# Expert loop handshakes: one starting credit on the gate, product and output-copy semaphores, with the waits renumbered

A Trainium2 kernel in raw Bass, reviewed for correctness before it was run.

## The reference

~~~python
import math
import jax
import jax.numpy as jnp
from jax import lax
import numpy as np
D_MODEL = 1024
BATCH = 1
SEQ = 256
DEPTH = 2
MEM_LEN = 256
ROPE_THETA = 500000.0
ROPE_FRAC = 4
LN_EPS = 1e-5
NEG_INF = -1e30
DEEPNORM_ALPHA = (2 * DEPTH) ** 0.25
DEEPNORM_BETA = (8 * DEPTH) ** -0.25
A_HEADS = 4
A_QK_DIM = D_MODEL // 32
A_V_DIM = 2 * A_QK_DIM
A_QBLK = 128
B_HEADS = 6
B_HEAD_DIM = D_MODEL // 16
B_GROUPS = ((128, 1), (512, 4), (2048, 16))
C_HEADS = 4
C_K_DIM = 3 * D_MODEL // 64
C_V_DIM = 3 * D_MODEL // 32
C_GATE_RANK = 16
C_GATE_TAU = 16.0
C_CHUNK = 16
IN_SPLITS = (
    A_HEADS * 2 * A_QK_DIM, A_HEADS * 2 * A_QK_DIM, A_HEADS * A_V_DIM,
    B_HEADS * B_HEAD_DIM, B_HEADS * B_HEAD_DIM, B_HEADS * B_HEAD_DIM,
    C_HEADS * C_K_DIM, C_HEADS * C_K_DIM, C_HEADS * C_V_DIM, C_HEADS * C_V_DIM,
    C_GATE_RANK,
)
IN_BOUNDS = tuple(int(c) for c in np.cumsum((0,) + IN_SPLITS))
IN_COLS = IN_BOUNDS[-1]
VALUE_SLOTS = (2, 5, 8)
XA_HEADS = 4
XA_HEAD_DIM = D_MODEL // XA_HEADS
F_DENSE = ((8 * D_MODEL // 3 + 127) // 128) * 128
N_EXPERTS = 8
TOP_K = 2
F_MOE = 7 * D_MODEL // 2
N_DENSE = (DEPTH + 1) // 2
N_MOE = DEPTH // 2
kernel_name = 'hybrid_diff_dilated_gla_deepnorm_moe'
def layer_norm(x, g, b):
    xf = x.astype(jnp.float32)
    mu = xf.mean(-1, keepdims=True)
    var = jnp.square(xf - mu).mean(-1, keepdims=True)
    return ((xf - mu) * lax.rsqrt(var + LN_EPS) * g + b).astype(x.dtype)
def rms_norm(x, g):
    xf = x.astype(jnp.float32)
    return (xf * lax.rsqrt(jnp.mean(xf * xf, -1, keepdims=True) + LN_EPS) * g).astype(x.dtype)
def apply_partial_rope(x, positions):
    rot = x.shape[-1] // ROPE_FRAC
    inv_freq = ROPE_THETA ** (-jnp.arange(0, rot, 2, dtype=jnp.float32) / rot)
    ang = positions.astype(jnp.float32)[..., None] * inv_freq
    bshape = ang.shape[:2] + (1,) * (x.ndim - 3) + ang.shape[-1:]
    cos = jnp.cos(ang).reshape(bshape).astype(x.dtype)
    sin = jnp.sin(ang).reshape(bshape).astype(x.dtype)
    x1, x2, xp = x[..., :rot // 2], x[..., rot // 2:rot], x[..., rot:]
    return jnp.concatenate([x1 * cos - x2 * sin, x2 * cos + x1 * sin, xp], axis=-1)
def diff_attention(q, k, v, lam, lam_init, norm_g):
    bsz, seq, heads, _, dqk = q.shape
    nqb = seq // A_QBLK
    scale = dqk ** -0.5
    q_blocks = q.reshape(bsz, nqb, A_QBLK, heads, 2, dqk).transpose(1, 0, 2, 3, 4, 5)
    starts = jnp.arange(nqb, dtype=jnp.int32) * A_QBLK
    kpos = jnp.arange(seq, dtype=jnp.int32)
    def one_block(args):
        qb, start = args
        s = jnp.einsum('bqhmd,bkhmd->bhmqk', qb, k, preferred_element_type=jnp.float32) * scale
        qpos = start + jnp.arange(A_QBLK, dtype=jnp.int32)
        causal = kpos[None, :] <= qpos[:, None]
        p = jax.nn.softmax(jnp.where(causal, s, NEG_INF), axis=-1)
        a = p[:, :, 0] - lam * p[:, :, 1]
        return jnp.einsum('bhqk,bkhd->bqhd', a.astype(v.dtype), v)
    o = lax.map(one_block, (q_blocks, starts))
    o = o.transpose(1, 0, 2, 3, 4).reshape(bsz, seq, heads, v.shape[-1])
    return rms_norm(o, norm_g) * (1.0 - lam_init)
def dilated_group(q, k, v, window, dilation):
    bsz, seq, heads, dh = q.shape
    span = window // dilation
    sub_len = seq // dilation
    nb = -(-sub_len // span)
    pad = nb * span - sub_len
    def to_blocks(t):
        t = t.reshape(bsz, sub_len, dilation, heads, dh).transpose(0, 2, 3, 1, 4)
        t = jnp.pad(t, ((0, 0), (0, 0), (0, 0), (0, pad), (0, 0)))
        return t.reshape(bsz, dilation, heads, nb, span, dh)
    def with_prev(t):
        prev = jnp.pad(t, ((0, 0), (0, 0), (0, 0), (1, 0), (0, 0), (0, 0)))[:, :, :, :-1]
        return jnp.concatenate([prev, t], axis=4)
    qb = to_blocks(q)
    kk = with_prev(to_blocks(k))
    vv = with_prev(to_blocks(v))
    s = jnp.einsum('brhnqd,brhnkd->brhnqk', qb, kk, preferred_element_type=jnp.float32) * dh ** -0.5
    qi = jnp.arange(span)[:, None]
    ki = jnp.arange(2 * span)[None, :]
    dist = qi + span - ki
    band = (dist >= 0) & (dist <= span)
    has_prev = (jnp.arange(nb) > 0)[:, None, None] | (ki >= span)[None]
    valid = band[None] & has_prev
    s = jnp.where(valid, s, NEG_INF)
    m = s.max(-1, keepdims=True)
    p = jnp.exp(s - m)
    l = p.sum(-1, keepdims=True)
    o = jnp.einsum('brhnqk,brhnkd->brhnqd', (p / l).astype(v.dtype), vv)
    lse = (m + jnp.log(l))[..., 0]
    def from_blocks(t):
        t = t.reshape((bsz, dilation, heads, nb * span) + t.shape[5:])[:, :, :, :sub_len]
        t = jnp.moveaxis(t, 3, 1)
        return t.reshape((bsz, seq, heads) + t.shape[4:])
    return from_blocks(o), from_blocks(lse)
def dilated_attention(q, k, v):
    outs, lses = zip(*[dilated_group(q, k, v, w, r) for (w, r) in B_GROUPS])
    wts = jax.nn.softmax(jnp.stack(lses, axis=0), axis=0)
    return jnp.einsum('gbsh,gbshd->bshd', wts.astype(q.dtype), jnp.stack(outs, axis=0))
def gla_chunked(q, k, v, log_a):
    bsz, seq, heads, dk = q.shape
    dv = v.shape[-1]
    n = seq // C_CHUNK
    def to_chunks(t):
        return t.astype(jnp.float32).reshape(bsz, n, C_CHUNK, heads, t.shape[-1]).transpose(0, 3, 1, 2, 4)
    q, k, v, log_a = map(to_chunks, (q, k, v, log_a))
    q = q * dk ** -0.5
    b = jnp.cumsum(log_a, axis=3)
    causal = jnp.tril(jnp.ones((C_CHUNK, C_CHUNK), dtype=bool))
    diff = b[:, :, :, :, None, :] - b[:, :, :, None, :, :]
    decay = jnp.exp(jnp.where(causal[:, :, None], diff, NEG_INF))
    scores = jnp.einsum('bhnid,bhnjd,bhnijd->bhnij', q, k, decay)
    o_intra = jnp.einsum('bhnij,bhnjv->bhniv', scores, v)
    b_last = b[:, :, :, -1]
    u = jnp.einsum('bhncd,bhncv->bhndv', k * jnp.exp(b_last[:, :, :, None] - b), v)
    def step(state, inp):
        g, u_n = inp
        return jnp.exp(g)[..., None] * state + u_n, state
    init = jnp.zeros((bsz, heads, dk, dv), jnp.float32)
    _, s_prev = lax.scan(step, init, (jnp.moveaxis(b_last, 2, 0), jnp.moveaxis(u, 2, 0)))
    s_prev = jnp.moveaxis(s_prev, 0, 2)
    o_inter = jnp.einsum('bhncd,bhndv->bhncv', q * jnp.exp(b), s_prev)
    return (o_intra + o_inter).transpose(0, 2, 3, 1, 4).reshape(bsz, seq, heads, dv)
def hybrid_mixer(x, positions, w_in, lam_q1, lam_k1, lam_q2, lam_k2, lam_init,
                 diff_g, gla_wa2, gla_ba, gla_g, w_out):
    bsz, seq, _ = x.shape
    h = x @ w_in
    qa, ka, va, qb, kb, vb, qc, kc, vc, gc, rc = jnp.split(h, IN_BOUNDS[1:-1], axis=-1)
    qa = apply_partial_rope(qa.reshape(bsz, seq, A_HEADS, 2, A_QK_DIM), positions)
    ka = apply_partial_rope(ka.reshape(bsz, seq, A_HEADS, 2, A_QK_DIM), positions)
    va = va.reshape(bsz, seq, A_HEADS, A_V_DIM)
    f32 = jnp.float32
    lam = (jnp.exp(jnp.sum(lam_q1.astype(f32) * lam_k1.astype(f32)))
           - jnp.exp(jnp.sum(lam_q2.astype(f32) * lam_k2.astype(f32))) + lam_init)
    oa = diff_attention(qa, ka, va, lam, lam_init, diff_g)
    qb = apply_partial_rope(qb.reshape(bsz, seq, B_HEADS, B_HEAD_DIM), positions)
    kb = apply_partial_rope(kb.reshape(bsz, seq, B_HEADS, B_HEAD_DIM), positions)
    vb = vb.reshape(bsz, seq, B_HEADS, B_HEAD_DIM)
    ob = dilated_attention(qb, kb, vb)
    log_a = jax.nn.log_sigmoid((rc @ gla_wa2 + gla_ba).astype(f32)) / C_GATE_TAU
    oc = gla_chunked(qc.reshape(bsz, seq, C_HEADS, C_K_DIM), kc.reshape(bsz, seq, C_HEADS, C_K_DIM),
                     vc.reshape(bsz, seq, C_HEADS, C_V_DIM), log_a.reshape(bsz, seq, C_HEADS, C_K_DIM))
    oc = rms_norm(oc, gla_g).astype(x.dtype) * jax.nn.silu(gc.reshape(bsz, seq, C_HEADS, C_V_DIM))
    o = jnp.concatenate([oa.reshape(bsz, seq, -1), ob.reshape(bsz, seq, -1),
                         oc.reshape(bsz, seq, -1)], axis=-1)
    return o @ w_out
def memory_cross_attention(x, mem, wq, wkv, wo):
    bsz, seq, _ = x.shape
    q = (x @ wq).reshape(bsz, seq, XA_HEADS, XA_HEAD_DIM)
    k, v = jnp.split(mem @ wkv, 2, axis=-1)
    k = k.reshape(bsz, mem.shape[1], XA_HEADS, XA_HEAD_DIM)
    v = v.reshape(bsz, mem.shape[1], XA_HEADS, XA_HEAD_DIM)
    s = jnp.einsum('bqhd,bkhd->bhqk', q, k, preferred_element_type=jnp.float32) * XA_HEAD_DIM ** -0.5
    p = jax.nn.softmax(s, axis=-1)
    o = jnp.einsum('bhqk,bkhd->bqhd', p.astype(v.dtype), v).reshape(bsz, seq, D_MODEL)
    return o @ wo
def swiglu(x, w13, w2):
    gate, up = jnp.split(x @ w13, 2, axis=-1)
    return (jax.nn.silu(gate) * up) @ w2
def moe_swiglu(x, router, w13, w2):
    logits = (x @ router).astype(jnp.float32)
    top_vals, top_idx = lax.top_k(logits, TOP_K)
    top_w = jax.nn.softmax(top_vals, axis=-1)
    gates = jnp.einsum('bsk,bske->bse', top_w, jax.nn.one_hot(top_idx, N_EXPERTS, dtype=jnp.float32))
    out = jnp.zeros_like(x)
    for e in range(N_EXPERTS):
        out = out + gates[..., e:e + 1].astype(x.dtype) * swiglu(x, w13[e], w2[e])
    return out
def setup_inputs(seed: int = 0) -> dict:
    key = jax.random.key(seed)
    ks = jax.random.split(key, 28)
    def nrm(k, shape, scale):
        return jax.random.normal(k, shape, jnp.float32) * scale
    def gain(k, shape):
        return 1.0 + 0.02 * jax.random.normal(k, shape, jnp.float32)
    def bias(k, shape):
        return 0.02 * jax.random.normal(k, shape, jnp.float32)
    col_scale = np.ones((IN_COLS,), np.float32)
    for slot in VALUE_SLOTS:
        col_scale[IN_BOUNDS[slot]:IN_BOUNDS[slot + 1]] = DEEPNORM_BETA
    offset = jax.random.randint(ks[2], (BATCH, 1), 0, 4096, dtype=jnp.int32)
    positions = (offset + jnp.arange(SEQ, dtype=jnp.int32)[None, :]).astype(jnp.int32)
    ds = D_MODEL ** -0.5
    return {
        'x': nrm(ks[0], (BATCH, SEQ, D_MODEL), 1.0),
        'mem': nrm(ks[1], (BATCH, MEM_LEN, D_MODEL), 1.0),
        'positions': positions,
        'w_in': nrm(ks[3], (DEPTH, D_MODEL, IN_COLS), ds) * jnp.asarray(col_scale),
        'lam_q1': nrm(ks[4], (DEPTH, A_QK_DIM), 0.1),
        'lam_k1': nrm(ks[5], (DEPTH, A_QK_DIM), 0.1),
        'lam_q2': nrm(ks[6], (DEPTH, A_QK_DIM), 0.1),
        'lam_k2': nrm(ks[7], (DEPTH, A_QK_DIM), 0.1),
        'diff_norm_g': gain(ks[8], (DEPTH, A_V_DIM)),
        'gla_wa2': nrm(ks[9], (DEPTH, C_GATE_RANK, C_HEADS * C_K_DIM), C_GATE_RANK ** -0.5),
        'gla_ba': nrm(ks[10], (DEPTH, C_HEADS * C_K_DIM), 0.1),
        'gla_norm_g': gain(ks[11], (DEPTH, C_V_DIM)),
        'w_out': nrm(ks[12], (DEPTH, D_MODEL, D_MODEL), ds * DEEPNORM_BETA),
        'ln_mix_g': gain(ks[13], (DEPTH, D_MODEL)),
        'ln_mix_b': bias(ks[14], (DEPTH, D_MODEL)),
        'xa_wq': nrm(ks[15], (DEPTH, D_MODEL, D_MODEL), ds),
        'xa_wkv': jnp.concatenate([nrm(ks[16], (DEPTH, D_MODEL, D_MODEL), ds),
                                   nrm(ks[17], (DEPTH, D_MODEL, D_MODEL), ds * DEEPNORM_BETA)], axis=-1),
        'xa_wo': nrm(ks[18], (DEPTH, D_MODEL, D_MODEL), ds * DEEPNORM_BETA),
        'ln_xa_g': gain(ks[19], (DEPTH, D_MODEL)),
        'ln_xa_b': bias(ks[20], (DEPTH, D_MODEL)),
        'ffd_w13': nrm(ks[21], (N_DENSE, D_MODEL, 2 * F_DENSE), ds * DEEPNORM_BETA),
        'ffd_w2': nrm(ks[22], (N_DENSE, F_DENSE, D_MODEL), F_DENSE ** -0.5 * DEEPNORM_BETA),
        'moe_router': nrm(ks[23], (N_MOE, D_MODEL, N_EXPERTS), ds),
        'moe_w13': nrm(ks[24], (N_MOE, N_EXPERTS, D_MODEL, 2 * F_MOE), ds * DEEPNORM_BETA),
        'moe_w2': nrm(ks[25], (N_MOE, N_EXPERTS, F_MOE, D_MODEL), F_MOE ** -0.5 * DEEPNORM_BETA),
        'ln_ffn_g': gain(ks[26], (DEPTH, D_MODEL)),
        'ln_ffn_b': bias(ks[27], (DEPTH, D_MODEL)),
    }
def reference(x, mem, positions, w_in, lam_q1, lam_k1, lam_q2, lam_k2, diff_norm_g, gla_wa2, gla_ba,
              gla_norm_g, w_out, ln_mix_g, ln_mix_b, xa_wq, xa_wkv, xa_wo, ln_xa_g, ln_xa_b,
              ffd_w13, ffd_w2, moe_router, moe_w13, moe_w2, ln_ffn_g, ln_ffn_b):
    for l in range(DEPTH):
        lam_init = 0.8 - 0.6 * math.exp(-0.3 * l)
        mix = hybrid_mixer(x, positions, w_in[l], lam_q1[l], lam_k1[l], lam_q2[l], lam_k2[l], lam_init,
                           diff_norm_g[l], gla_wa2[l], gla_ba[l], gla_norm_g[l], w_out[l])
        x = layer_norm(DEEPNORM_ALPHA * x + mix, ln_mix_g[l], ln_mix_b[l])
        xa = memory_cross_attention(x, mem, xa_wq[l], xa_wkv[l], xa_wo[l])
        x = layer_norm(DEEPNORM_ALPHA * x + xa, ln_xa_g[l], ln_xa_b[l])
        if l % 2 == 0:
            f = swiglu(x, ffd_w13[l // 2], ffd_w2[l // 2])
        else:
            f = moe_swiglu(x, moe_router[l // 2], moe_w13[l // 2], moe_w2[l // 2])
        x = layer_norm(DEEPNORM_ALPHA * x + f, ln_ffn_g[l], ln_ffn_b[l])
    return x
_drawn_inputs = setup_inputs
def setup_inputs(seed=0):
    import zlib
    import numpy as np
    out = dict(_drawn_inputs(seed))
    spreads = {}
    factors = {'lam_q1': 5.85,
     'lam_k1': 2.85,
     'lam_q2': 8.0,
     'lam_k2': 4.877,
     'diff_norm_g': 23.648,
     'gla_wa2': 2.9,
     'gla_ba': 7.247,
     'gla_norm_g': 21.625}
    for name, (base, spread) in spreads.items():
        noise = np.random.default_rng([zlib.crc32(name.encode()), seed]).standard_normal(out[name].shape)
        drawn = base * np.exp(spread * noise) if base else spread * noise
        out[name] = jnp.asarray(drawn.astype(out[name].dtype))
    for name, factor in factors.items():
        out[name] = (out[name] * factor).astype(out[name].dtype)
    return out
~~~

## The kernel before

This version passed the check below.

Parts that the change does not touch are left out, as marked.

~~~python
import math
from contextlib import ExitStack
import numpy as np
import concourse.bass as bass
from concourse import mybir
F32 = mybir.dt.float32
I32 = mybir.dt.int32
ALU = mybir.AluOpType
ACT = mybir.ActivationFunctionType
AX = mybir.AxisListType.X
P = 128
D = 1024
S = 256
T = S // P
KC = D // P
N = 512
DEPTH = 2
ALPHA = (2 * DEPTH) ** 0.25
EPS = 1e-5
NEG = -1e30
THETA = 500000.0
AH, AQ, AV = 4, 32, 64
BH, BD = 6, 64
CH, CK, CV, CR = 4, 48, 96, 16
TAU = 16.0
XH, XD = 4, 256
A_Q, A_K, A_VAL = 0, 256, 512
B_Q, B_K, B_VAL = 768, 1152, 1536
C_Q, C_K, C_VAL, C_G, C_RANK = 1920, 2112, 2304, 2688, 3072
IN_COLS = 3088
F_DENSE = 2816
NE, F_MOE = 8, 3584
EXTRA = 3
ROPE = 8
DENSE_SLOTS = 3
MOE_SLOTS = 7
IN_P, KV_P, OUT_P, Q_P, O_P = 6, 4, 2, 2, 2
MIX_PANELS = IN_P + KV_P + OUT_P + Q_P + O_P
FFN_CHUNKS = -(-F_DENSE // N)
# ... lines 40 to 42 left out
DENSE_PANELS = L1 + MIX_PANELS
MOE_PAIRS = F_MOE // N
ITEM_PANELS = 3 * MOE_PAIRS
UNITS = 7
LEVELS = 7
GSTEPS = LEVELS + 2
MAGIC = 1.5 * 2.0 ** 23
# ... lines 50 to 74 left out
def bass_decoder(nc, a, out):
    ctx = ExitStack()
    with ctx:
        def sb(name, shape, dt=F32):
            return ctx.enter_context(nc.sbuf_tensor(name, shape, dt))
        def sem(name):
            return ctx.enter_context(nc.semaphore(name))
# ... lines 82 to 163 left out
        ps = ctx.enter_context(nc.psum_tensor("ps", [P, 8, N], F32))
# ... lines 165 to 207 left out
        sel_ready, gsel_ready = sem("sel_ready"), sem("gsel_ready")
        g_ready, g_taken = sem("g_ready"), sem("g_taken")
        u_ready, he_ready = sem("u_ready"), sem("he_ready")
        misc_ready = [sem(f"misc_ready{b}") for b in range(2)]
        misc_taken = [sem(f"misc_taken{b}") for b in range(2)]
        y_ready, y_act, y_dve = sem("y_ready"), sem("y_act"), sem("y_dve")
        acc_init = sem("acc_init")
        out_done = sem("out_done")
# ... lines 216 to 218 left out
        CONSTS = 15
        TURN = {"mem": 0, "x0": 1}
# ... lines 221 to 246 left out
        def _(sp):
# ... lines 248 to 272 left out
            def item_panel(i, j, e, first):
                if j < 2 * MOE_PAIRS:
                    src = a["moe_w13"][0, e].rearrange("(c p) n -> p c n", p=P)[
                        :, :, (j % 2) * F_MOE + j // 2 * N:(j % 2) * F_MOE + j // 2 * N + N]
                else:
                    r = 4 * (j - 2 * MOE_PAIRS)
                    src = a["moe_w2"][0, e].rearrange("(c p) n -> p c n", p=P)[:, r:r + 4, :]
                if not first:
# ... lines 281 to 314 left out
        def _(act):
# ... lines 316 to 338 left out
            def take(l, n, t, dst, signal):
# ... lines 340 to 344 left out
                signal_count[signal.name] += 1
                act.sem_inc(acc_taken[b], 1)
            signal_count = {h_act.name: 0, kv_act.name: 0, q_act.name: 0}
            def turn(m, dst):
# ... lines 349 to 357 left out
            for l in range(DEPTH):
# ... lines 359 to 387 left out
                for u in range(UNITS + 1):
                    if u < UNITS:
                        U = UNITS * l + u
# ... lines 391 to 403 left out
                            if c1 > 2:
                                done(ins)
                        if c1 == 6:
                            ins = act.copy(pT[:, 2:6, :], ps[:, 3, :].rearrange("p (c s) -> p c s", c=4))
                        ins.then_inc(turn_taken, 1)
                act.wait_ge(dec_diff, l + 1)
                done(act.activation(dec, dec, ACT.Abs))
                act.activation(dec, dec, ACT.Exp, scale=-1.0).then_inc(dec_exp, 1)
                act.wait_ge(gla_out, l + 1)
                done(act.activation(zz[:, 0:2, :], ps[:, 2:4, 0:CH * CV], ACT.Square))
                act.activation(h[:, :, C_G:C_RANK], h[:, :, C_G:C_RANK], ACT.Silu).then_inc(gla_square, 1)
                turn(TURN["mix", l], xT)
                turn(TURN["x1", l], xT)
                for n in range(Q_P):
                    take(l, IN_P + KV_P + OUT_P + n, 0, q_tok[:, 0, n * N:(n + 1) * N], q_act)
                turn(TURN["q", l], xT)
                for t in range(T):
                    X = T * l + t
                    act.wait_ge(xmax_ready, X + 1)
                    for i in range(XH):
                        ins = act.activation(s4[:, t, i, :], ps[:, 4 + i, 0:S], ACT.Exp, bias=nmax[:, t, i:i + 1],
                                             scale=XD ** -0.5, accum_out=sums[:, 4 * t + i:4 * t + i + 1])
                    ins.then_inc(xp_ready, 1)
                    act.wait_ge(xturn_ready, X + 1)
                    done(act.copy(pT[:, 0:4, :], ps[:, 2, :].rearrange("p (c s) -> p c s", c=4)))
                    act.copy(pT[:, 4:8, :], ps[:, 3, :].rearrange("p (c s) -> p c s", c=4)).then_inc(xturn_taken, 1)
                turn(TURN["xa", l], xT)
                turn(TURN["x2", l], xT)
                if l == 0:
                    for n in range(FFN_CHUNKS + 1):
                        if n < FFN_CHUNKS:
                            w = min(N, F_DENSE - n * N)
                            for t in range(T):
                                u = acc_use(l, MIX_PANELS + 2 * n)
                                act.wait_ge(acc_ready[t], u // 2 + 1)
                                if n >= 1:
                                    act.wait_ge(hg_ready, 2 * (n - 1) + t + 1)
                                act.activation(sg[:, t, 0:w], ps[:, t, 0:w], ACT.Silu).then_inc(silu_ready, 1)
                                act.wait_ge(silu_ready, 2 * n + t + 1)
                                act.sem_inc(acc_taken[t], 1)
                        if n >= 1:
                            m = n - 1
                            c = min(4, F_DENSE // P - 4 * m)
                            act.wait_ge(hT_psum[0], m + 1)
                            act.copy(hT[:, 4 * m:4 * m + c, 0:P],
                                     ps[:, 4 + 2 * (m % 2), 0:c * P].rearrange("p (c s) -> p c s", c=c))\
                                .then_inc(hT_sb[0], 1)
                    turn(TURN["x3", l], xT)
            act.wait_ge(gate_diff, 1)
            act.activation(rmx[:, 2, :], rmx[:, 2, :], ACT.Exp).then_inc(gate_exp, 1)
            def misc(j, i, dst, groups):
                q = 2 + j
                b, uses = q % 2, q // 2
                act.wait_ge(misc_ready[b], (uses + 1) if j < 0 else 7 * i + (uses + 1))
                act.copy(dst, ps[:, 6 + b, 0:groups * P].rearrange("p (c s) -> p c s", c=groups))\
                    .then_inc(misc_taken[b], 1)
            def gather_taken(i, j):
                for g in range(2):
                    misc(j + g, i, xe[:, 4 * g:4 * g + 4, :], 4)
            gather_taken(0, -2)
            act.wait_ge(table_ready, 1)
            n_items = act.value_load(table_i[0:1, 0:1], min_val=NE, max_val=NE + EXTRA)
            with act.Fori(0, n_items) as i:
                for n in range(MOE_PAIRS):
                    act.wait_ge(g_ready, MOE_PAIRS * i + (n + 1))
                    if n >= 2:
                        act.wait_ge(he_ready, MOE_PAIRS * i + (n - 1))
                    act.activation(sge[:, n % 2, :], ps[:, 2 * (n % 2), :], ACT.Silu).then_inc(g_taken, 1)
                    if n >= 2:
                        misc(n - 2, i, heT[:, 4 * (n - 2):4 * (n - 1), :], 4)
                misc(5, i, heT[:, 20:24, :], 4)
                gather_taken(i, 6)
                misc(8, i, heT[:, 24:28, :], 4)
                misc(9, i, gselT.rearrange("p (c s) -> p c s", c=2), 2)
                act.wait_ge(y_ready, i + 1)
                act.copy(y[:, 0:N], ps[:, 4, :]).then_inc(y_act, 1)
        @block.vector
        def _(dve):
            step = [0]
            def done(ins):
                step[0] += 1
                ins.then_inc(vstep, 1)
                dve.wait_ge(vstep, step[0])
            signal_count = {h_dve.name: 0, kv_dve.name: 0, q_dve.name: 0}
            def take(l, n, t, dst, signal):
                u = acc_use(l, n)
                b = 2 * (u % 2) + t
                dve.wait_ge(acc_ready[b], u // 2 + 1)
                dve.tensor_copy(dst, ps[:, b, :]).then_inc(signal, 1)
                signal_count[signal.name] += 1
                dve.wait_ge(signal, signal_count[signal.name])
                dve.sem_inc(acc_taken[b], 1)
            def turn(m, dst):
                for b in (1, 3):
                    t, g = divmod(b, 2)
                    dve.wait_ge(tp_ready[b], m + 1)
                    dve.tensor_copy(dst[:, 4 * g:4 * g + 4, t * P:(t + 1) * P],
                                    ps[:, 4 + b, :].rearrange("p (c s) -> p c s", c=4)).then_inc(tp_taken[b], 1)
            def norm_of(k, n, width):
                done(dve.tensor_scalar(var[:, 0:n], var[:, 0:n], 1.0 / width, EPS, ALU.mult, ALU.add))
                dve.sem_inc(var_ready, 1)
                dve.wait_ge(rstd_ready, k + 1)
            def layer_norm(k, xx):
                for t in range(T):
                    for g in range(2):
                        ins = dve.bn_stats(stats[:, t, g, :], xx[:, t, g * N:(g + 1) * N])
                done(ins)
                for t in range(T):
                    ins = dve.bn_aggr(mv[:, t, :], stats[:, t, :, :])
                done(ins)
                done(dve.tensor_scalar(var[:, 0:T], mv[:, :, 1], EPS, None, ALU.add))
                dve.sem_inc(var_ready, 1)
                l, s = divmod(k, 3)
                dve.wait_ge(rstd_ready, 5 * l + 3 + s)
                for t in range(T):
                    ins = dve.tensor_scalar(xx[:, t, :], xx[:, t, :], mv[:, t, 0:1], rstd[:, t:t + 1],
                                            ALU.subtract, ALU.mult)
                done(ins)
                dve.wait_ge(ln_in, 32 * (k + 1))
                for op, n in ((ALU.mult, 0), (ALU.add, 1)):
                    ins = dve.tensor_tensor(xx, xx, ln_gb[:, n, :].unsqueeze(1).to_broadcast([P, T, D]), op)
                    done(ins)
                dve.sem_inc(ln_done, 1)
            def residual(l, n0, xx):
                for n in range(2):
                    for t in range(T):
                        u = acc_use(l, n0 + n)
# ... lines 531 to 533 left out
                        done(dve.scalar_tensor_tensor(xs, xs, ALPHA, ps[:, b, :], ALU.mult, ALU.add))
                        dve.sem_inc(acc_taken[b], 1)
            turn(TURN["mem"], memT)
            turn(TURN["x0"], xT)
# ... lines 538 to 549 left out
            done(dve.tensor_scalar(angr[:, 1, :, :], angr[:, 1, :, :], math.pi / 2, None, ALU.add))
            dve.sem_inc(angles, 1)
            def rope(base, heads, width, pairs, stride):
                v = h[:, :, base:base + heads * width].rearrange("p t (h k) -> p t h k", k=width)
# ... lines 554 to 565 left out
            for l in range(DEPTH):
# ... lines 567 to 572 left out
                rope(B_Q, 2 * BH, BD, BD // 8, 1)
                dve.sem_inc(rope_done, 1)
                take(l, IN_P, 1, o_tok[:, 1, 0:N], kv_dve)
                lv = lamv[:, l, :, :].rearrange("p (m two) k -> p m two k", two=2)
                done(dve.tensor_tensor(lamp[:, :, :], lv[:, :, 0, :], lv[:, :, 1, :], ALU.mult))
                done(dve.tensor_reduce(lams[:, 0:2], lamp[:, :, :], AX, ALU.add))
                dve.sem_inc(lam_dots, 1)
                done(dve.tensor_scalar(g_a[:, l, :], g_a[:, l, :], 1.0 - lam_init, None, ALU.mult))
                take(l, IN_P + 1, 1, o_tok[:, 1, N:D], kv_dve)
# ... lines 582 to 586 left out
                done(dve.scalar_tensor_tensor(zz[:, 1, :], zz[:, 0, :], -1.0, zz[:, 0, :], ALU.mult, ALU.max))
                dve.sem_inc(z_abs, 1)
                take(l, IN_P + 3, 1, v_mem[:, 1, N:D], kv_dve)
                done(dve.tensor_scalar(zz[:, 0, :], zz[:, 0, :], 0.0, 1.0 / TAU, ALU.min, ALU.mult))
# ... lines 591 to 606 left out
                def masked_max(u):
                    U = UNITS * l + u
# ... lines 609 to 619 left out
                    done(ins)
                    dve.sem_inc(score_taken, 1)
                    if u < 4:
                        w = P * (u % 2 + 1)
                        done(dve.tensor_reduce(nmax[:, u % 2, :], s4[:, u % 2, :, 0:w], AX, ALU.max, negate=True))
                    else:
# ... lines 626 to 628 left out
                        done(ins)
                    dve.sem_inc(max_ready, 1)
                def difference(u):
                    dve.wait_ge(probs_ready, UNITS * l + u + 1)
# ... lines 633 to 646 left out
                for u in range(UNITS):
# ... lines 648 to 651 left out
                    if u == 4:
                        dve.wait_ge(pv_done, UNITS * l + 4)
                        dve.wait_ge(tp_ready[3], TURN["k", l] + 1)
                        done(dve.tensor_copy(o_tok[:, :, 0:S], ps[:, 0, :].rearrange("p (t n) -> p t n", t=T)))
                        dve.sem_inc(oa_taken, 1)
                hv = [P, T, AH, AV]
                sq = zz[:, 0:2, 0:S].rearrange("p t (h k) -> p t h k", h=AH)
# ... lines 659 to 692 left out
                done(dve.tensor_copy(d7[:, :, 1, :], bc[:, :, 1, :]))
                dve.sem_inc(dec_diff, 1)
                dve.wait_ge(dec_exp, l + 1)
                def products(s):
# ... lines 697 to 702 left out
                def combine(s):
# ... lines 704 to 712 left out
                    done(ins)
                    dve.sem_inc(level_taken, 1)
                products(1)
                for s in range(GSTEPS):
# ... lines 717 to 728 left out
                done(dve.tensor_tensor(o_tok[:, :, S + BH * BD:D], o_tok[:, :, S + BH * BD:D], h[:, :, C_G:C_RANK], ALU.mult))
                dve.sem_inc(mixed, 1)
                turn(TURN["mix", l], xT)
                residual(l, IN_P + KV_P, x)
# ... lines 733 to 737 left out
                def cross_max(t):
                    dve.wait_ge(xs_ready, T * l + t + 1)
                    done(dve.tensor_reduce(nmax[:, t, :], ps[:, 4:8, 0:S], AX, ALU.max, negate=True))
                    done(dve.tensor_scalar(nmax[:, t, :], nmax[:, t, :], XD ** -0.5, None, ALU.mult))
                    dve.sem_inc(xmax_ready, 1)
                cross_max(0)
                for t in range(T):
# ... lines 745 to 754 left out
                    done(ins)
                    dve.sem_inc(xo_taken, 1)
                turn(TURN["xa", l], xT)
                residual(l, IN_P + KV_P + OUT_P + Q_P, x)
                layer_norm(3 * l + 1, x[:, :, :])
                turn(TURN["x2", l], xT)
                if l == 0:
                    for n in range(FFN_CHUNKS + 1):
                        if n < FFN_CHUNKS:
                            w = min(N, F_DENSE - n * N)
                            for t in range(T):
# ... lines 766 to 772 left out
                                dve.wait_ge(hg_ready, 2 * n + t + 1)
                                dve.sem_inc(acc_taken[2 + t], 1)
                        if n >= 1:
                            m = n - 1
# ... lines 777 to 784 left out
                            xs = x[:, t, n * N:(n + 1) * N]
                            ins = dve.scalar_tensor_tensor(xs, xs, ALPHA, ps[:, 4 + 2 * t + n, :], ALU.mult, ALU.add)
                    done(ins)
                    layer_norm(3 * l + 2, x[:, :, :])
                    turn(TURN["x3", l], xT)
            dve.tensor_scalar(acc, x[:, :, :], ALPHA, None, ALU.mult).then_inc(acc_init, 1)
            dve.wait_ge(logit_psum, 1)
            full = [P, T, NE]
            def over(v):
                return v.unsqueeze(2).to_broadcast(full)
            done(dve.tensor_copy(lg[:, 0], ps[:, 4, 0:T * NE].rearrange("p (t e) -> p t e", t=T)))
            for c in range(2):
                done(dve.tensor_reduce(rmx[:, c, :], lg[:, c], AX, ALU.max))
                done(dve.tensor_tensor(rtmp[:, :, :], lg[:, c], over(rmx[:, c, :]), ALU.is_equal))
                done(dve.tensor_tensor(rtmp[:, :, :], rtmp[:, :, :], desc.unsqueeze(1).to_broadcast(full), ALU.mult))
                done(dve.tensor_reduce(rmx[:, 3, :], rtmp[:, :, :], AX, ALU.max))
                done(dve.tensor_tensor(oh[:, c], rtmp[:, :, :], over(rmx[:, 3, :]), ALU.is_equal))
                if c == 0:
                    done(dve.tensor_scalar(rtmp[:, :, :], oh[:, 0], -3e38, None, ALU.mult))
                    done(dve.tensor_tensor(lg[:, 1], rtmp[:, :, :], lg[:, 0], ALU.add))
            done(dve.tensor_tensor(chosen[:, :, :], oh[:, 0], oh[:, 1], ALU.add))
            dve.sem_inc(chosen_ready, 1)
            done(dve.tensor_tensor(rmx[:, 2, :], rmx[:, 1, :], rmx[:, 0, :], ALU.subtract))
            dve.sem_inc(gate_diff, 1)
            dve.wait_ge(gate_exp, 1)
            done(dve.tensor_scalar(rmx[:, 3, :], rmx[:, 2, :], 1.0, None, ALU.add))
            done(dve.reciprocal(rmx[:, 0, :], rmx[:, 3, :]))
            done(dve.tensor_tensor(rmx[:, 1, :], rmx[:, 0, :], rmx[:, 2, :], ALU.mult))
            done(dve.memset(gates[:, :, :], 0.0))
            done(dve.memset(slot[:, :, :], -1.0))
            done(dve.tensor_tensor(gates[:, :, 0:NE], oh[:, 0], over(rmx[:, 0, :]), ALU.mult))
            done(dve.tensor_tensor(rtmp[:, :, :], oh[:, 1], over(rmx[:, 1, :]), ALU.mult))
            done(dve.tensor_tensor(gates[:, :, 0:NE], gates[:, :, 0:NE], rtmp[:, :, :], ALU.add))
            dve.wait_ge(rank2_psum, 1)
            done(dve.tensor_tensor(rtmp[:, :, :], ps[:, 5, 0:T * NE].rearrange("p (t e) -> p t e", t=T), chosen[:, :, :],
                                   ALU.mult))
            done(dve.tensor_scalar(oh[:, 0], chosen[:, :, :], -1.0, 1000.0, ALU.add, ALU.mult))
            done(dve.tensor_tensor(slot[:, :, 0:NE], rtmp[:, :, :], oh[:, 0], ALU.add))
            done(dve.tensor_scalar(cnt[:, 0, :], ps[:, 5, 32:32 + NE], float(P), None, ALU.is_gt))
            done(dve.tensor_tensor_scan(cnt[:, 1, :], ones[:, 0:NE], cnt[:, 0, :], 0.0, ALU.mult, ALU.add))
            done(dve.tensor_scalar(table[:, 0:1], cnt[:, 1, NE - 1:NE], float(NE), None, ALU.add))
            done(dve.tensor_tensor(cnt[:, 2, :], cnt[:, 1, :], cnt[:, 0, :], ALU.subtract))
            for r in range(EXTRA):
                done(dve.tensor_scalar(wr[:, r, :], cnt[:, 2, :], float(r), None, ALU.is_equal))
                done(dve.tensor_tensor(wr[:, r, :], wr[:, r, :], cnt[:, 0, :], ALU.mult))
                wb = wr[:, r, :].unsqueeze(1).to_broadcast(full)
                done(dve.tensor_tensor(cnt[:, 3, :], wr[:, r, :], eid, ALU.mult))
                done(dve.tensor_reduce(table[:, r + 1:r + 2], cnt[:, 3, :], AX, ALU.add))
                done(dve.tensor_tensor(rtmp[:, :, :], gates[:, :, 0:NE], wb, ALU.mult))
                done(dve.tensor_reduce(gates[:, :, NE + r:NE + r + 1].rearrange("p t o -> p (t o)"), rtmp[:, :, :], AX, ALU.add))
                done(dve.tensor_scalar(rtmp[:, :, :], slot[:, :, 0:NE], float(P), None, ALU.subtract))
                done(dve.tensor_tensor(rtmp[:, :, :], rtmp[:, :, :], wb, ALU.mult))
                done(dve.tensor_reduce(slot[:, :, NE + r:NE + r + 1].rearrange("p t o -> p (t o)"), rtmp[:, :, :], AX, ALU.add))
            done(dve.tensor_copy(table_i[:, :], table[:, :]))
            dve.sem_inc(table_ready, 1)
            def select(i):
                for t in range(T):
                    ins = dve.tensor_scalar(sel[:, t, :], iota, slot[:, t, bass.ds(i, 1)], None, ALU.is_equal)
                ins.then_inc(sel_ready, 1)
            select(0)
            n_items = dve.value_load(table_i[0:1, 0:1], min_val=NE, max_val=NE + EXTRA)
            with dve.Fori(0, n_items) as i:
                for t in range(T):
                    ins = dve.tensor_scalar(gsel[:, t, :], iota, slot[:, t, bass.ds(i, 1)], gates[:, t, bass.ds(i, 1)],
                                            ALU.is_equal, ALU.mult)
                ins.then_inc(gsel_ready, 1)
                for n in range(MOE_PAIRS):
                    dve.wait_ge(g_taken, MOE_PAIRS * i + (n + 1))
                    dve.wait_ge(u_ready, MOE_PAIRS * i + (n + 1))
                    if n >= 2:
                        b, uses = n % 2, n // 2
                        dve.wait_ge(misc_ready[b], 7 * i + (uses + 1))
                    dve.tensor_tensor(hge[:, n % 2, :], sge[:, n % 2, :], ps[:, 2 * (n % 2) + 1, :], ALU.mult)\
                        .then_inc(he_ready, 1)
                    if n == 3:
                        dve.wait_ge(sel_ready, i + 1)
                        select(i + 1)
                dve.wait_ge(y_ready, i + 1)
                dve.tensor_copy(y[:, N:D], ps[:, 5, :]).then_inc(y_dve, 1)
                for t in range(T):
                    for n in range(2):
                        j = 10 + 2 * t + n
                        b, uses = j % 2, (2 + j) // 2
                        dve.wait_ge(misc_ready[b], 7 * i + (uses + 1))
                        xs = acc[:, t, n * N:(n + 1) * N]
                        dve.tensor_tensor(xs, xs, ps[:, 6 + b, :], ALU.add).then_inc(misc_taken[b], 1)
                        dve.wait_ge(misc_taken[b], 7 * i + (uses + 1))
            layer_norm(5, acc)
        @block.tensor
        def _(pe):
            def turn(m, src, waits=()):
                for s_, v_ in waits:
                    pe.wait_ge(s_, v_)
                for b in range(4):
                    t, g = divmod(b, 2)
                    if m:
                        pe.wait_ge(tp_taken[b], m)
                    for c in range(4):
                        k = 4 * g + c
                        ins = pe.transpose(ps[:, 4 + b, c * P:(c + 1) * P], src[:, t, k * P:(k + 1) * P], ident)
                    ins.then_inc(tp_ready[b], 1)
            def turned(m):
                for b in range(4):
                    pe.wait_ge(tp_taken[b], m + 1)
            def gemm(l, n, lhs):
                p, u = panel(l, n), acc_use(l, n)
                _, _, w = w_panel(l, n).shape
                rhs = slot_view(p, (P, KC, w), DENSE_SLOTS)
                pe.wait_ge(panel_in[p % DENSE_SLOTS], 16 * (p // DENSE_SLOTS + 1))
                for t in range(T):
                    b = 2 * (u % 2) + t
                    if u >= 2:
                        pe.wait_ge(acc_taken[b], u // 2)
                    for k in range(KC):
                        ins = pe.matmul(ps[:, b, 0:w], lhs[:, k, t * P:(t + 1) * P], rhs[:, k, :],
                                        start=(k == 0), stop=(k == KC - 1))
                    if t == 0:
                        ins.then_inc(acc_ready[b], 1)
                pe_count[0] += 1
                ins.then_inc(acc_ready[b], 1)
                pe.wait_ge(acc_ready[b], u // 2 + 1)
                pe.sem_inc(panel_used, 1)
            pe_count = [0]
            pe.wait_ge(x_in, 48)
            turn(TURN["mem"], o_tok)
            turn(TURN["x0"], x)
            turned(TURN["x0"])
            pe.wait_ge(const_in, 16 * (CONSTS + 1))
            for l in range(DEPTH):
# ... lines 914 to 971 left out
                def turn_probs(u):
                    U = UNITS * l + u
# ... lines 974 to 1060 left out
                for t in range(T):
                    if t + 1 < T:
                        cross_scores(t + 1)
                    X = T * l + t
# ... lines 1065 to 1087 left out
                if l == 0:
# ... lines 1089 to 1091 left out
                            if m >= 2:
                                pe.wait_ge(hT_sb[t], m - 1)
                            for c in range(min(4, F_DENSE // P - 4 * m)):
                                ins = pe.transpose(ps[:, 4 + 2 * (m % 2) + t, c * P:(c + 1) * P],
                                                   hg[:, m % 2, t, c * P:(c + 1) * P], ident)
                            ins.then_inc(hT_psum[t], 1)
                    for n in range(FFN_CHUNKS):
                        gemm(l, MIX_PANELS + 2 * n, xT)
                        gemm(l, MIX_PANELS + 2 * n + 1, xT)
                        if n >= 1:
                            turn_chunk(n - 1)
                    turn_chunk(FFN_CHUNKS - 1)
                    for t in range(T):
                        pe.wait_ge(hT_sb[t], FFN_CHUNKS)
                    for j in range(W2_P):
                        n = MIX_PANELS + 2 * FFN_CHUNKS + j
                        p = panel(l, n)
                        shape = w_panel(l, n).shape
                        rhs = slot_view(p, shape, DENSE_SLOTS)
                        pe.wait_ge(panel_in[p % DENSE_SLOTS], 16 * (p // DENSE_SLOTS + 1))
                        for t in range(T):
                            for g in range(2):
                                for c in range(shape[1]):
                                    k = 4 * j + c
                                    ins = pe.matmul(ps[:, 4 + 2 * t + g, :], hT[:, k, t * P:(t + 1) * P],
                                                    rhs[:, c, g * N:(g + 1) * N], start=(k == 0),
                                                    stop=(k == F_DENSE // P - 1))
                        ins.then_inc(panel_used, 1)
                    pe.wait_ge(panel_used, L1)
                    pe.sem_inc(w2_ready, 1)
                    turn(TURN["x3", l], x, ((ln_done, 3 * l + 3),))
                    turned(TURN["x3", l])
            for t in range(T):
                for k in range(KC):
                    ins = pe.matmul(ps[:, 4, t * NE:(t + 1) * NE], xT[:, k, t * P:(t + 1) * P], w_router[:, k, :],
                                    start=(k == 0), stop=(k == KC - 1))
            ins.then_inc(logit_psum, 1)
            pe.wait_ge(chosen_ready, 1)
            pe.matmul(ps[:, 5, 0:NE], before, chosen[:, 0, :], start=True, stop=True)
            pe.matmul(ps[:, 5, NE:2 * NE], before, chosen[:, 1, :], start=True, stop=False)
            pe.matmul(ps[:, 5, NE:2 * NE], ones, chosen[:, 0, :], start=False, stop=True)
            pe.matmul(ps[:, 5, 32:32 + NE], ones, chosen[:, 0, :], start=True, stop=False)
            pe.matmul(ps[:, 5, 32:32 + NE], ones, chosen[:, 1, :], start=False, stop=True).then_inc(rank2_psum, 1)
            def misc_bank(j, i):
                q = 2 + j
                b, uses = q % 2, q // 2
                if j >= 0:
                    pe.wait_ge(misc_taken[b], 7 * i + uses)
                return b
            def gather(i, j, count):
                pe.wait_ge(sel_ready, count)
                for g in range(2):
                    b = misc_bank(j + g, i)
                    for c in range(4):
                        for t in range(T):
                            k = 4 * g + c
                            ins = pe.matmul(ps[:, 6 + b, c * P:(c + 1) * P], x[:, t, k * P:(k + 1) * P], sel[:, t, :],
                                            start=(t == 0), stop=(t == T - 1))
                    ins.then_inc(misc_ready[b], 1)
            def turn_item(n, i, j):
                pe.wait_ge(he_ready, MOE_PAIRS * i + (n + 1))
                b = misc_bank(j, i)
                for c in range(4):
                    ins = pe.transpose(ps[:, 6 + b, c * P:(c + 1) * P], hge[:, n % 2, c * P:(c + 1) * P], ident)
                ins.then_inc(misc_ready[b], 1)
            gather(0, -2, 1)
            pe.wait_ge(table_ready, 1)
            n_items = pe.value_load(table_i[0:1, 0:1], min_val=NE, max_val=NE + EXTRA)
            with pe.Fori(0, n_items) as i:
                def arrived(j):
                    pe.wait_ge(moe_in[j % MOE_SLOTS], 48 * i + 16 * (j // MOE_SLOTS + 1))
                for b in range(2):
                    pe.wait_ge(misc_taken[b], 7 * i + 1)
                for n in range(MOE_PAIRS):
                    for g, (ready, taken) in enumerate(((g_ready, g_taken), (u_ready, he_ready))):
                        j = 2 * n + g
                        rhs = slot_view(j, (P, KC, N), MOE_SLOTS)
                        arrived(j)
                        if n >= 2:
                            pe.wait_ge(taken, MOE_PAIRS * i + (n - 1))
                        elif n == 0:
                            pe.wait_ge(taken, MOE_PAIRS * i)
                        for k in range(KC):
                            ins = pe.matmul(ps[:, 2 * (n % 2) + g, :], xe[:, k, :], rhs[:, k, :],
                                            start=(k == 0), stop=(k == KC - 1))
                        ins.then_inc(ready, 1)
                        pe.wait_ge(ready, MOE_PAIRS * i + (n + 1))
                        pe.sem_inc(moe_used, 1)
                    if n >= 1:
                        turn_item(n - 1, i, n - 1)
                gather(i, 6, i + 2)
                for jj in range(MOE_PAIRS):
                    j = 2 * MOE_PAIRS + jj
                    rhs = slot_view(j, (P, 4, D), MOE_SLOTS)
                    arrived(j)
                    if jj == 0:
                        pe.wait_ge(y_act, i)
                        pe.wait_ge(y_dve, i)
                        pe.wait_ge(misc_taken[1], 7 * i + 4)
                        pe.wait_ge(misc_taken[0], 7 * i + 4)
                    if jj == 6:
                        pe.wait_ge(misc_taken[0], 7 * i + 6)
                    for g in range(2):
                        for c in range(4):
                            k = 4 * jj + c
                            ins = pe.matmul(ps[:, 4 + g, :], heT[:, k, :], rhs[:, c, g * N:(g + 1) * N],
                                            start=(k == 0), stop=(k == 4 * MOE_PAIRS - 1))
                    ins.then_inc(moe_used, 1)
                    if jj == 0:
                        turn_item(6, i, 8)
                        pe.wait_ge(gsel_ready, i + 1)
                        b = misc_bank(9, i)
                        for t in range(T):
                            ins = pe.transpose(ps[:, 6 + b, t * P:(t + 1) * P], gsel[:, t, :], ident)
                        ins.then_inc(misc_ready[b], 1)
                pe.wait_ge(moe_used, ITEM_PANELS * (i + 1))
                pe.sem_inc(y_ready, 1)
                pe.wait_ge(y_act, i + 1)
                pe.wait_ge(y_dve, i + 1)
                for t in range(T):
                    for n in range(2):
                        b = misc_bank(10 + 2 * t + n, i)
                        pe.matmul(ps[:, 6 + b, :], gselT[:, t * P:(t + 1) * P], y[:, n * N:(n + 1) * N],
                                  start=True, stop=True).then_inc(misc_ready[b], 1)
_INS = ["x", "mem", "positions", "w_in", "lam_q1", "lam_k1", "lam_q2", "lam_k2", "diff_norm_g", "gla_wa2", "gla_ba",
        "gla_norm_g", "w_out", "ln_mix_g", "ln_mix_b", "xa_wq", "xa_wkv", "xa_wo", "ln_xa_g", "ln_xa_b",
        "ffd_w13", "ffd_w2", "moe_router", "moe_w13", "moe_w2", "ln_ffn_g", "ln_ffn_b"]
def kernel(**inputs):
    import concourse.bacc as bacc
    from concourse.bass_utils import run_bass_kernel_spmd as run
    nc = bacc.Bacc("TRN2", target_bir_lowering=False, num_devices=1)
    given = {name: np.ascontiguousarray(inputs[name]) for name in _INS}
    given.update(shape_constants())
    arrays, args = {}, {}
    for name, value in given.items():
        arrays[f"in_{name}_dram"] = value
        args[name] = nc.dram_tensor(f"in_{name}_dram", value.shape, mybir.dt.from_np(value.dtype),
                                    kind="ExternalInput").ap()
    result = nc.dram_tensor("out_0_dram", (1, S, D), F32, kind="ExternalOutput").ap()
    bass_decoder(nc, args, result)
    r = run(nc, [arrays], core_ids=[0])
    return r.results[0]["out_0_dram"]
~~~

## The change

The MoE item loop hands PSUM banks and staging tiles between TensorE, ScalarE and VectorE through `g_taken`, `he_ready`, `y_act` and `y_dve`. This version gives each of the four one increment before the loop, issued by the engine that raises it inside the loop. Every wait on them is raised by one, so the first trip waits for a real credit where it used to wait for zero. The numbering then matches `misc_taken`, which already enters the loop at one per bank.

~~~diff
--- before.py
+++ after.py
@@ -460,15 +460,17 @@
             def gather_taken(i, j):
                 for g in range(2):
                     misc(j + g, i, xe[:, 4 * g:4 * g + 4, :], 4)
             gather_taken(0, -2)
+            act.sem_inc(g_taken, 1)
+            act.sem_inc(y_act, 1)
             act.wait_ge(table_ready, 1)
             n_items = act.value_load(table_i[0:1, 0:1], min_val=NE, max_val=NE + EXTRA)
             with act.Fori(0, n_items) as i:
                 for n in range(MOE_PAIRS):
                     act.wait_ge(g_ready, MOE_PAIRS * i + (n + 1))
                     if n >= 2:
-                        act.wait_ge(he_ready, MOE_PAIRS * i + (n - 1))
+                        act.wait_ge(he_ready, MOE_PAIRS * i + n)
                     act.activation(sge[:, n % 2, :], ps[:, 2 * (n % 2), :], ACT.Silu).then_inc(g_taken, 1)
                     if n >= 2:
                         misc(n - 2, i, heT[:, 4 * (n - 2):4 * (n - 1), :], 4)
                 misc(5, i, heT[:, 20:24, :], 4)
@@ -841,16 +843,18 @@
                 for t in range(T):
                     ins = dve.tensor_scalar(sel[:, t, :], iota, slot[:, t, bass.ds(i, 1)], None, ALU.is_equal)
                 ins.then_inc(sel_ready, 1)
             select(0)
+            dve.sem_inc(he_ready, 1)
+            dve.sem_inc(y_dve, 1)
             n_items = dve.value_load(table_i[0:1, 0:1], min_val=NE, max_val=NE + EXTRA)
             with dve.Fori(0, n_items) as i:
                 for t in range(T):
                     ins = dve.tensor_scalar(gsel[:, t, :], iota, slot[:, t, bass.ds(i, 1)], gates[:, t, bass.ds(i, 1)],
                                             ALU.is_equal, ALU.mult)
                 ins.then_inc(gsel_ready, 1)
                 for n in range(MOE_PAIRS):
-                    dve.wait_ge(g_taken, MOE_PAIRS * i + (n + 1))
+                    dve.wait_ge(g_taken, MOE_PAIRS * i + (n + 2))
                     dve.wait_ge(u_ready, MOE_PAIRS * i + (n + 1))
                     if n >= 2:
                         b, uses = n % 2, n // 2
                         dve.wait_ge(misc_ready[b], 7 * i + (uses + 1))
@@ -1148,9 +1152,9 @@
                             ins = pe.matmul(ps[:, 6 + b, c * P:(c + 1) * P], x[:, t, k * P:(k + 1) * P], sel[:, t, :],
                                             start=(t == 0), stop=(t == T - 1))
                     ins.then_inc(misc_ready[b], 1)
             def turn_item(n, i, j):
-                pe.wait_ge(he_ready, MOE_PAIRS * i + (n + 1))
+                pe.wait_ge(he_ready, MOE_PAIRS * i + (n + 2))
                 b = misc_bank(j, i)
                 for c in range(4):
                     ins = pe.transpose(ps[:, 6 + b, c * P:(c + 1) * P], hge[:, n % 2, c * P:(c + 1) * P], ident)
                 ins.then_inc(misc_ready[b], 1)
@@ -1167,11 +1171,11 @@
                         j = 2 * n + g
                         rhs = slot_view(j, (P, KC, N), MOE_SLOTS)
                         arrived(j)
                         if n >= 2:
-                            pe.wait_ge(taken, MOE_PAIRS * i + (n - 1))
+                            pe.wait_ge(taken, MOE_PAIRS * i + n)
                         elif n == 0:
-                            pe.wait_ge(taken, MOE_PAIRS * i)
+                            pe.wait_ge(taken, MOE_PAIRS * i + 1)
                         for k in range(KC):
                             ins = pe.matmul(ps[:, 2 * (n % 2) + g, :], xe[:, k, :], rhs[:, k, :],
                                             start=(k == 0), stop=(k == KC - 1))
                         ins.then_inc(ready, 1)
@@ -1184,10 +1188,10 @@
                     j = 2 * MOE_PAIRS + jj
                     rhs = slot_view(j, (P, 4, D), MOE_SLOTS)
                     arrived(j)
                     if jj == 0:
-                        pe.wait_ge(y_act, i)
-                        pe.wait_ge(y_dve, i)
+                        pe.wait_ge(y_act, i + 1)
+                        pe.wait_ge(y_dve, i + 1)
                         pe.wait_ge(misc_taken[1], 7 * i + 4)
                         pe.wait_ge(misc_taken[0], 7 * i + 4)
                     if jj == 6:
                         pe.wait_ge(misc_taken[0], 7 * i + 6)
@@ -1205,10 +1209,10 @@
                             ins = pe.transpose(ps[:, 6 + b, t * P:(t + 1) * P], gsel[:, t, :], ident)
                         ins.then_inc(misc_ready[b], 1)
                 pe.wait_ge(moe_used, ITEM_PANELS * (i + 1))
                 pe.sem_inc(y_ready, 1)
-                pe.wait_ge(y_act, i + 1)
-                pe.wait_ge(y_dve, i + 1)
+                pe.wait_ge(y_act, i + 2)
+                pe.wait_ge(y_dve, i + 2)
                 for t in range(T):
                     for n in range(2):
                         b = misc_bank(10 + 2 * t + n, i)
                         pe.matmul(ps[:, 6 + b, :], gselT[:, t * P:(t + 1) * P], y[:, n * N:(n + 1) * N],
~~~

## The check

The check is the build for the chip, then a run in the instruction-level simulator with its race detector on. The run must end, and the outputs must be finite and agree with the reference within bounds. The ways it can end:

A. it passes
B. a data race: two accesses to the same memory (SBUF, PSUM or DRAM) that nothing orders, a PSUM bank conflict among them
C. a semaphore race: a wait that different increments can meet, or an increment or clear that is not ordered with a wait and can change what the wait sees
D. deadlock or hang: instructions wait on each other for ever, whether the build finds the cycle, the simulator stops, or the run times out
E. NaN or inf turns up in an output or on the way
F. wrong values: finite, but they differ from the reference by more than the check allows
G. a read of memory that was never written or still holds another tile's data, or an access out of bounds
H. the build refuses the kernel: no space, an operand or instruction that the hardware rules do not allow, or a check of the builder such as low-precision accumulation
I. the chip stops the program with an error

## The review, before the run

The edit changes only semaphore counts. The risks are a wait left unshifted, a wait shifted the wrong way, and a credit that can be confused with a later increment.

**g_taken.** ScalarE raises it once before the loop and seven times per trip.
- After the activation for pair n of trip i the value is 1 + 7i + n + 1 = 7i + n + 2. VectorE waits for exactly that before reading `sge`.
- Before TensorE overwrites bank `2 * (n % 2)` at n >= 2, pair n-2 must be taken, which is 1 + 7i + (n-1) = 7i + n. The new wait is `MOE_PAIRS * i + n`.
- At n == 0 all earlier trips must be done: 7i + 1, as written.
- n == 1 has no wait of its own, as before. The n == 0 wait already covers the whole previous trip.

**he_ready.** VectorE raises it once before the loop and seven times per trip.
- `turn_item(n, …)` needs product n, which is 7i + n + 2. This matches, and n = 6 gives 7i + 8, the full count for that trip.
- ScalarE reuses `sge[:, n % 2]` once product n-2 is done: 7i + n. This matches.
- TensorE reaches this semaphore through the shared `taken` tuple for the u banks, so the two edited lines cover both semaphores. No g/u asymmetry remains.

**y_act and y_dve.** Each has one credit and one increment per trip.
- At `jj == 0`, banks 4 and 5 must be free of trip i-1's copies: 1 + i. The wait is `i + 1`.
- Before the scatter matmuls read `y`, this trip's copies must be done: i + 2. Both waits match.

**A missed waiter.** In the code shown, the only waits on these four names are in the ScalarE, VectorE and TensorE MoE code, and all are shifted. A waiter in the unshown sync-engine code would now pass one early. That code's visible protocol for weight panels is `moe_used`, which does not change.

**Deadlock on the first trip.**
- TensorE's n == 0 now needs `g_taken` = 1. ScalarE raises it after `gather_taken(0, -2)`, which needs only TensorE's preloop gather.
- `he_ready` = 1 comes right after `select(0)`, and neither credit waits on TensorE's loop.
- The `y` credits are issued in the same places. No cycle forms.

**Semaphore race.**
- Each credit comes from the engine whose later instructions raise the same semaphore, and it precedes them in program order.
- The Trainium skill's PSUM page warns that a sequencer-side increment does not show that earlier engine work has completed. No reader uses a credit that way: it only says that nothing was outstanding before trip 0. The data in `xe` is still guarded by `misc_taken[b]` >= 7i + 1, and `sel` by `sel_ready`.
- The same pattern, `sem_inc` followed later by `then_inc` on one semaphore, already passes in `panel_used` and `moe_used`.
- The reverse order, which would need a wait between, does not occur: the credits are outside the loop.

**Data and bank hazards.** Each in-loop wait names the same producing instruction as before, so no edge is lost on PSUM banks 0 to 5, `sge`, `hge`, `heT` or `y`. The `misc_ready` and `misc_taken` counts on banks 6 and 7 are untouched.

**Build.** The wait values are the same affine form in `i`. The largest new one is 7i + 8, at most 78 over eleven items. `sem_inc` on ScalarE and VectorE is already used elsewhere.

**Numerics.** No arithmetic, shape or address changes, so values, finiteness and initialisation are as in the passing version.

The place that deserves the least trust is `he_ready`. It has three kinds of consumer with different offsets, one of them hidden behind `taken`. Worked out above, all agree.

Chances: A 94%, B 1%, C 2%, D 1.5%, E 0.2%, F 0.5%, G 0.2%, H 0.5%, I 0.1%.

Forecast: A

## The result

The version passed the check.

## Which parts matter

Each of these was run through the same check:

- the change without its part at lines 845 to 852 (from `n_items = dve.value_load(table_i[0:1, 0:1], min_val=NE, max_val=NE + E`) of the kernel before: deadlocked ("DeadlockException: Deadlock detected! / simulate(): machine quiescent with 40 timeline(s) still parked — deadlock: /   core 0 I-1098: parked on SemWait { wait: SyncWait { sync_type: semaphore, id: 201, ant_name: Some("g_ready"), wait_mode: sem_ge_reg, wait_value: None, wait_reg: Some("Activation_tmp_1095") }, receive_overhead_ns: 8 }")
- the change without its part at lines 1171 to 1173 (from `pe.wait_ge(taken, MOE_PAIRS * i + (n - 1))`) of the kernel before: passed the check
- the change without its part at lines 1188 to 1210 (from `pe.wait_ge(y_act, i)`) of the kernel before: failed with a data race ("RaceCondition: Single-core race (core 0) / READ(xT) without proper synchronization with prior op WRITE(xT) which is Activation instruction #240, but this READ is only synchronized with Activation instructions through #238. / Prior Instruction I-1147 : ACT TensorCopy wait:S[y_ready]>=R[Activation_tmp_1144] out=[dt.float32@xT_set+1024:[[2048, 128], [1, 512]]] in=[dt.float32@ps_set+2048:[[4096, 128], [1, 512]]]  update:S[y_act]++1")

## Why

The change adds one increment to each of four semaphores before the loop and raises every shown wait on them by one. It holds because each wait then names the same producer instruction as before, and the first-trip waits that used to be for zero are met by the credits. The three runs show which parts carry weight.

**The scatter's read of `y`.** On trip i, `act.copy(y[:, 0:N], ps[:, 4, :]).then_inc(y_act, 1)` takes `y_act` from i + 1 to i + 2. The matmuls that read `y` follow `pe.wait_ge(y_act, i + 2)`, so they follow that copy.

With the y waits put back and the credits kept, the wait is `i + 1`, which the credit and the earlier trips already meet. That run failed with a data race on this copy: its input `ps_set+2048` is bank 4 and it updates `S[y_act]`. The tool calls the memory `xT` and does not name the reader's instruction. The scatter matmul is the reader the code suggests.

That part also covers the `jj == 0` waits. From the second trip on, TensorE has already waited for the same count at the end of the trip before, so by the code the later pair is what matters. Splitting them was not run.

**The credits on VectorE.** Without that part, `he_ready` and `y_dve` get no credit and the `g_taken` wait on VectorE goes back to `n + 1`. The run deadlocked. In code order on the first trip:
- TensorE runs the gate matmul of pair 0, then waits for `he_ready` >= 1 before the up matmul of pair 0. Only that later matmul raises `u_ready` to 1.
- VectorE waits for `u_ready` >= 1 before the product that raises `he_ready` to 1.

TensorE waits for VectorE's product, and VectorE waits for TensorE's later matmul. ScalarE finishes its first activation and waits for the second `g_ready`. The message shows ScalarE parked on `g_ready`. It does not print the wait value or the other engines, so the cycle itself is read from the code.

**TensorE's waits on `taken`.** With these put back, the check still passed, although the waits are then one too low.
- For n >= 2, TensorE has already run `turn_item(n - 2, …)`, whose wait is `he_ready` >= 7i + n. Product n-2 is therefore done, which frees the up bank.
- That product itself waited for `g_taken` >= 7i + n, so activation n-2 is done and the gate bank is free.
- At n == 0 on later trips, `turn_item(6, i, 8)` of the trip before waited for 7i + 1 in the new trip's numbering.

These waits are redundant orderings in this loop. The same path covers ScalarE's `he_ready` wait before it reuses `sge`: `g_ready` for pair n comes after `turn_item(n - 2, …)`. Lowering that one was not run.

**Slips that would break it, not run alone.**
- VectorE's `g_taken` left at `n + 1` would be met after activation n-1, and `sge` for pair n could be read while it is written.
- `turn_item` left at `n + 1` would be met by product n-1, so the transpose could read `hge` too early. It would also remove the path that makes the `taken` waits redundant.

**Not settled.** The ScalarE part and the `turn_item` part were never left out alone, and the VectorE credits were not separated from the VectorE wait.

## On a chip

No run shown was on a chip. The ordering rests on waits in the code, which do not depend on timing. The four credits assume that the semaphores are zero when the kernel starts, as the older numbering did; nothing shown tests that on hardware.

## The review in hindsight

The forecast was right. The deciding step was to count each producer's value with the credit included and compare it with each wait: "Each in-loop wait names the same producing instruction as before, so no edge is lost". The first-trip check, that "neither credit waits on TensorE's loop", closed the deadlock question.

One question was left unasked, though the forecast did not need it. The review compared the numbers and did not ask which of the edited waits another wait already implies. It put least trust in `he_ready`, partly for the consumer "hidden behind `taken`". The run that put the `taken` waits back passed, because `turn_item(n - 2, …)` precedes pair n on TensorE and already waits for product n-2. Following TensorE's program order from `turn_item` to the next pair would have shown it. The y waits, where the older numbers do race, got only two lines, though correct ones.

## What to carry to other kernels

When a semaphore gets a starting credit, recount every wait on it with the credit included. A wait left one too low can be met by the credit and let a read pass its write, as the y waits showed; raised waits without the credit can deadlock on the first trip. Then ask which waits are already implied by an earlier wait on the same engine: a pass with such a wait left low does not show that its number is right, since another path may be ordering the accesses.
